# A change to a kernel

A Trainium2 kernel in raw Bass. Each change is traced through the code before it is run; then its result is given, and at the end why.

## The inputs

From the reference program:

~~~python
D_MODEL = 1024
BATCH = 1
SEQ = 512
DEPTH = 1
CHUNK = 64
EPS = 1e-6
FFN_DIM = 2816
GLA_HEADS = 4
GLA_DK = D_MODEL // 2
GLA_DV = D_MODEL
GLA_HK = GLA_DK // GLA_HEADS
GLA_HV = GLA_DV // GLA_HEADS
GLA_GK_RANK = 16
GLA_GATE_NORM = 16.0
SSM_D_INNER = 2 * D_MODEL
SSM_HEADDIM = 64
SSM_HEADS = SSM_D_INNER // SSM_HEADDIM
SSM_GROUPS = 8
SSM_HPG = SSM_HEADS // SSM_GROUPS
SSM_DSTATE = 128
SSM_CONV = 4
SSM_CONV_DIM = SSM_D_INNER + 2 * SSM_GROUPS * SSM_DSTATE
ATT_HEADS = 16
ATT_HD = D_MODEL // ATT_HEADS
ATT_W = ATT_HEADS * ATT_HD
ATT_LEFT_CHUNKS = 8
ATT_MAX_REL = 256
N_BRANCH = 3
IN_SIZES = (GLA_DK, GLA_DK, GLA_DV, GLA_DV, GLA_GK_RANK, SSM_D_INNER, SSM_CONV_DIM, SSM_HEADS, ATT_W, ATT_W, ATT_W, N_BRANCH * D_MODEL)
N_IN = sum(IN_SIZES)
kernel_name = 'hybrid_gla_ssd_chunkattn_macaron'
F32 = jnp.float32
~~~

The reference program's inputs, by name, type and shape:

~~~text
x: float32 [1, 512, 1024]
ffn1_norm: float32 [1, 1024]
ffn1_w_gate: float32 [1, 1024, 2816]
ffn1_w_up: float32 [1, 1024, 2816]
ffn1_w_down: float32 [1, 2816, 1024]
mix_norm: float32 [1, 1024]
w_in: float32 [1, 1024, 15408]
gla_w_gk: float32 [1, 16, 512]
gla_b_gk: float32 [1, 512]
gla_norm: float32 [1, 256]
ssm_conv_w: float32 [1, 4, 4096]
ssm_conv_b: float32 [1, 4096]
ssm_dt_bias: float32 [1, 32]
ssm_A_log: float32 [1, 32]
ssm_D: float32 [1, 32]
ssm_norm: float32 [1, 2048]
attn_rel_bias: float32 [1, 513, 16]
gate_bias: float32 [1, 3072]
w_branch_gla: float32 [1, 1024, 1024]
w_branch_ssm: float32 [1, 2048, 1024]
w_branch_attn: float32 [1, 1024, 1024]
w_out: float32 [1, 1024, 1024]
ffn2_norm: float32 [1, 1024]
ffn2_w_gate: float32 [1, 1024, 2816]
ffn2_w_up: float32 [1, 1024, 2816]
ffn2_w_down: float32 [1, 2816, 1024]
final_norm: float32 [1024]
~~~

## The kernel

This version passes the check below. Parts that the changes do not touch are left out, as marked.

~~~python
from contextlib import ExitStack
import numpy as np
import concourse.bass as bass
from concourse import mybir
F32 = mybir.dt.float32
F32R = mybir.dt.float32r
ALU = mybir.AluOpType
ACT = mybir.ActivationFunctionType
P = 128
T = 512
D = 1024
KT = D // P
FFN = 2816
FT = FFN // P
TT = T // P
CH = 64
NCH = T // CH
HG = 4
NG = 8
HPG = 4
HS = NG * HPG
# ... lines 22 to 51 left out
C_DTB = C_ALOG + HS
NCST = C_DTB + HS
# ... lines 54 to 57 left out
        return At(self.k + d, self.i, self.per)
    @property
    def value(self):
        return self.k + self.per * self.i if self.per else self.k
    @property
    def slot(self):
        return self.k % RING
    @property
    def turn(self):
        return self.k // RING + ((self.per // RING) * self.i if self.per else 0)
    @property
    def free(self):
        return self.turn + 1
    @property
    def read(self):
        return self.turn + 2
ROUND = {
    "scalar": {
        "conv_begun": 4, "conv_tanh": 4, "x_copied": 1, "b_copied": 1, "decay_exp": 1, "z_tanh": 2,
        "ssm_squares": 4, "ssm_hi": 2,
        "gla_exp": 1, "gla_kt_copied": 1, "gla_r_tanh": 2, "gla_squares": 4, "gla_hi": 2,
# ... lines 79 to 91 stand in the diff
        "gla_a_done": 1, "gla_kt_turned": 1, "gla_u_done": 2, "gla_o_done": 1, "gla_turned": 1,
        "att_s": 4, "att_turned": 4, "att_pv": 4, "att_o_turned": 1,
    },
}
PER = {name: k for sems in ROUND.values() for name, k in sems.items()}
def after(name, r, j=0):
    return PER[name] * (r + 1) + j + 1
def last(name, r):
    return PER[name] * (r + 1) + PER[name] if not isinstance(r, int) or r >= 0 else PER[name]
def build(nc, a, out):
    ctx = ExitStack()
    with ctx:
        def sb(name, shape, dt=F32, stack=None):
            return (stack or ctx).enter_context(nc.sbuf_tensor(name, shape, dt))
        h = sb("h", [P, KT, T])
        UH = sb("UH", [P, KT, T], F32R)
        UL = sb("UL", [P, KT, T], F32R)
        RAW = sb("RAW", [P, RING, SLAB])
        WH = sb("WH", [P, RING, SLAB], F32R)
        WL = sb("WL", [P, RING, SLAB], F32R)
        cst = sb("cst", [P, NCST])
        half_gate_bias = sb("half_gate_bias", [P, 3 * KT])
        ident = sb("ident", [P, P])
        ones = sb("ones", [P, P])
        after_s = sb("after_s", [P, P])
        upto_t = sb("upto_t", [P, P])
        causal = sb("causal", [P, CH])
        minus_half = sb("minus_half", [P, TT])
# ... lines 120 to 131 stand in the diff
        rms = sb("rms", [P, T])
        r = ExitStack()
        acc = sb("acc", [P, T], F32, r)
        acc_pool = sb("acc_pool", [P, T], F32, r)
        sq_pool = sb("sq_pool", [P, T], F32, r)
        sq = sb("sq", [P, 2, T], F32, r)
        diag = sb("diag", [P, TT, P], F32, r)
        HH = sb("HH", [P, FT, T], F32R, r)
        HL = sb("HL", [P, FT, T], F32R, r)
        hid = sb("hid", [P, RING, T], F32, r)
        r.close()
        r = ExitStack()
        SH = sb("SH", [P, 2 * NG, T], F32R, r)
        SL = sb("SL", [P, 2 * NG, T], F32R, r)
        w = ExitStack()
        XT = sb("XT", [P, 2, T], F32, w)
        BT = sb("BT", [P, T], F32, w)
        CT = sb("CT", [P, T], F32, w)
        CV = sb("CV", [P, 2, T], F32, w)
        TH = sb("TH", [P, 2, T], F32, w)
        ZS = sb("ZS", [P, TT, 256], F32, w)
        prep = ExitStack()
        dtv = sb("dtv", [P, T], F32, prep)
        dtw = sb("dtw", [P, 6, P], F32, prep)
        prep.close()
        XDT = sb("XDT", [P, TT, 256], F32, w)
# ... lines 158 to 163 stand in the diff
        ST = sb("ST", [P, 256], F32, w)
# ... lines 165 to 170 stand in the diff
        GH = sb("GH", [P, KT, T], F32R, r)
        GL = sb("GL", [P, KT, T], F32R, r)
        w = ExitStack()
        KK = sb("KK", [P, TT, P], F32, w)
        GV = sb("GV", [P, TT, 256], F32, w)
        GR = sb("GR", [P, TT, 256], F32, w)
        GTH = sb("GTH", [P, 2, T], F32, w)
        GA = sb("GA", [P, TT, CH], F32, w)
        GS = sb("GS", [P, NCH, 256], F32, w)
        GO = sb("GO", [P, TT, 256], F32, w)
        EL = sb("EL", [P, NCH], F32, w)
        gss4 = sb("gss4", [P, TT], F32, w)
        gla_dump = sb("gla_dump", [P, 256], F32, w)
        w.close()
        AH = sb("AH", [P, KT, T], F32R, r)
        AL = sb("AL", [P, KT, T], F32R, r)
        merged = sb("merged", [P, KT, T], F32, r)
        w = ExitStack()
        BB = sb("BB", [P, HG, T], F32, w)
        EX = sb("EX", [P, 4, T], F32, w)
# ... lines 191 to 197 left out
        w.close()
        w = ExitStack()
        AQ, AK = [None, None], [None, None]
# ... lines 201 to 213 left out
        w.close()
        w = ExitStack()
        MH = sb("MH", [P, KT, T], F32R, w)
        ML = sb("ML", [P, KT, T], F32R, w)
        w.close()
        r.close()
        G = ctx.enter_context(nc.psum_tensor("G", [P, 3, T], F32))
        I01 = ctx.enter_context(nc.psum_tensor("I01", [P, 2 * T], F32))
        I2 = ctx.enter_context(nc.psum_tensor("I2", [P, T], F32))
        I34 = ctx.enter_context(nc.psum_tensor("I34", [P, 2 * T], F32))
        sems = {}
# ... lines 225 to 244 left out
        dt_act, dt_dve, dt_pe, dt_pool = sem("dt_act"), sem("dt_dve"), sem("dt_pe"), sem("dt_pool")
# ... lines 246 to 252 left out
        def inc(ins, name):
            return ins.then_inc(sems[name], 1)
        HID0, GATE0, RES0 = 2, 1, 2
        def update(c):
            bank, k = c % 2, c // 2 % 2
            return (I01, I34)[c // 4][:, bank * T + k * 256:bank * T + (k + 1) * 256]
        def bc(ap, n):
            return ap.unsqueeze(len(ap.shape)).to_broadcast(list(ap.shape) + [n])
        def over_tiles(ap):
            return ap.unsqueeze(1).to_broadcast([P, TT, HS])
        block = ctx.enter_context(nc.Block())
        @block.sync
        def _(sp):
# ... lines 266 to 276 left out
            sp.wait_ge(consts, N_CONSTS)
# ... lines 278 to 281 left out
                    n = At(j, i, RING)
                    sp.wait_ge(split_lo, n.value - (RING - 1))
                    load(n)
            for n in range(N_SLABS // RING * RING, N_SLABS):
                sp.wait_ge(split_lo, n - (RING - 1))
                load(At(n))
        @block.gpsimd
        def _(pool):
            for name, k in ROUND["gpsimd"].items():
                pool.sem_inc(sems[name], k)
            step = [0]
            def link(ins):
                step[0] += 1
                ins.then_inc(consts, 1)
                pool.wait_ge(consts, step[0])
            link(nc.gpsimd.memset(ones[:], 1.0))
            link(nc.gpsimd.memset(minus_half[:], -0.5))
            link(nc.gpsimd.memset(wgk_raw, 0.0))
            link(nc.gpsimd.memset(ident[:], 0.0))
            link(nc.gpsimd.affine_select(out=ident[:], in_=ident[:], compare_op=ALU.not_equal, fill=1.0, base=0,
                                         pattern=[[-1, P]], channel_multiplier=1))
# ... lines 303 to 308 stand in the diff
            link(nc.gpsimd.tensor_copy(causal[0:CH, :], upto_t[0:CH, 0:CH]))
            link(nc.gpsimd.tensor_copy(causal[CH:P, :], upto_t[CH:P, CH:P]))
            assert step[0] == N_CONSTS
# ... lines 312 to 317 stand in the diff
                d = ggrp[:, 2:6].unsqueeze(1).unsqueeze(3).to_broadcast([P, TT, HPG, CH])
                x4 = XD[:].rearrange("p j (r c) -> p j r c", r=HPG)
                inc(nc.gpsimd.tensor_tensor(x4, x4, d, ALU.mult), "xd_ready")
                pool.wait_ge(sems["ssm_var"], after("ssm_var", g))
                inc(nc.gpsimd.tensor_tensor(rstd4[:], var4[:], minus_half[:], ALU.pow), "ssm_rstd")
            def gla(hd):
                pool.wait_ge(sems["gla_var"], after("gla_var", hd))
                inc(nc.gpsimd.tensor_tensor(rstd4[:], var4[:], minus_half[:], ALU.pow), "gla_rstd")
            def ffn(f):
                def tile(ft, t):
                    pool.wait_ge(gate_ready, FT * f + ft + 1)
                    nc.gpsimd.tensor_tensor(hid[:, t, :], hid[:, t, :], rms[:], ALU.mult).then_inc(gate_rms, 1)
                tile(0, 0)
                with pool.Fori(0, FT // 3) as i:
                    for t in range(3):
                        tile(3 * i + t + 1, (t + 1) % 3)
            def dt_softplus():
                step = [0]
                def link(ins):
                    step[0] += 1
                    ins.then_inc(dt_pool, 1)
                    pool.wait_ge(dt_pool, step[0])
                g = nc.gpsimd
                v, low, e, s, z2, z = (dtw[:, k, :] for k in range(6))
                dt = SC[:, 4:8, :].rearrange("p j h -> p (j h)")
                pool.wait_ge(dt_act, 1)
                pool.wait_ge(dt_dve, 4)
                link(g.tensor_tensor(z, e, z, ALU.mult))
                link(g.tensor_tensor(z2, z, z, ALU.mult))
                link(g.tensor_scalar(s, z2, 1.0 / 17, 1.0 / 15, ALU.mult, ALU.add))
                for odd in (13, 11, 9, 7, 5, 3):
                    link(g.tensor_tensor(s, s, z2, ALU.mult))
                    link(g.tensor_scalar(s, s, 1.0 / odd, None, ALU.add))
                link(g.tensor_tensor(s, s, z2, ALU.mult))
                link(g.tensor_scalar(s, s, 2.0, 2.0, ALU.mult, ALU.add))
                link(g.tensor_tensor(s, s, z, ALU.mult))
                link(g.tensor_scalar(low, v, 0.0, None, ALU.max))
                link(g.tensor_tensor(dt, s, low, ALU.add))
                pool.wait_ge(dt_act, 2)
                link(g.tensor_scalar(s, dt, -1.0, None, ALU.mult))
# ... lines 358 to 363 stand in the diff
                    pool.wait_ge(pool_squared, 2 * m - 1)
                dst = sq_pool if m else acc_pool
                nc.gpsimd.tensor_tensor(dst[:], h[:, m, :], h[:, m, :], ALU.mult).then_inc(pool_squared, 1)
                if m:
                    pool.wait_ge(pool_squared, 2 * m)
                    nc.gpsimd.tensor_tensor(acc_pool[:], acc_pool[:], sq_pool[:], ALU.add).then_inc(pool_squared, 1)
            norm(0)
            pool.wait_ge(wgk_landed, 3 * 16)
            nc.gpsimd.tensor_copy(WGK[:], wgk_raw).then_inc(wgk_split, 1)
            pool.wait_ge(wgk_split, 1)
            nc.gpsimd.tensor_tensor(WGK[32:64, :], wgk_raw[32:64, :], WGK[32:64, :].bitcast(F32),
                                    ALU.subtract).then_inc(wgk_split, 1)
            pool.wait_ge(wgk_split, 2)
            ffn(0)
            norm(1)
            for m in range(KT):
                pool.wait_ge(uh_ready, 16 + m + 1)
                nc.gpsimd.tensor_tensor(UL[:, m, :], ut[:, m % 3, :], UH[:, m, :].bitcast(F32),
# ... lines 382 to 387 stand in the diff
            pool.wait_ge(gk_pool, 1)
            nc.gpsimd.memset(RM[:].rearrange("p (c t) -> p c t", t=CH)[:, :, 0:1], 0.0).then_inc(gk_pool, 1)
            for hd in range(HG - 1):
                gla(hd)
            k_last = At(W_GLA + 6 * (HG - 1) + 3)
            pool.wait_ge(g_free[k_last.slot], k_last.read)
            for s in range(2):
                nc.gpsimd.memset(bias[0:CH, s, T - CH:T], MASKED).then_inc(bias_masked, 1)
            gla(HG - 1)
            norm(2)
            ffn(1)
            norm(3)
        @block.tensor
        def _(pe):
            for name, k in ROUND["tensor"].items():
                pe.sem_inc(sems[name], k)
            mm = nc.tensor.matmul
            def need_slab(n):
                pe.wait_ge(split_lo, n.value + 1)
            def blocks(dst, n, k0, k1, RH, RL, begin, end):
                ins = None
                for which, (W, R) in enumerate(((WH, RH), (WH, RL), (WL, RH))):
                    for k in range(k0, k1):
                        ins = mm(dst, W[:, n.slot, (k - k0) * P:(k - k0 + 1) * P], R[:, k, :],
# ... lines 412 to 414 left out
            def fm(dst, n, RH, RL):
                need_slab(n)
                blocks(dst, n, 0, KT, RH, RL, True, True).then_inc(slab_done, 1)
            def fm_piece(dst, n, RH, RL, piece):
# ... lines 419 to 422 left out
                for k in range(k0, k0 + 4):
                    ins = mm(dst, W[:, n.slot, k * P:(k + 1) * P], R[:, k, :], start=piece == 0 and k == 0,
# ... lines 425 to 427 left out
            def fm_fresh(dst, n, stage, source=(UH, UL, uh_ready, ul_ready)):
                RH, RL, hi_ready, lo_ready = source
                need_slab(n)
                for k in range(KT):
                    pe.wait_ge(hi_ready, 8 * stage + k + 1)
                    mm(dst, WH[:, n.slot, k * P:(k + 1) * P], RH[:, k, :], start=k == 0, stop=False)
                    mm(dst, WL[:, n.slot, k * P:(k + 1) * P], RH[:, k, :], start=False, stop=False)
                    pe.wait_ge(lo_ready, 8 * stage + k + 1)
                    ins = mm(dst, WH[:, n.slot, k * P:(k + 1) * P], RL[:, k, :], start=False, stop=k == KT - 1)
                ins.then_inc(slab_done, 1)
            def fm_by_tile(dst, n):
                need_slab(n)
                for k in range(KT):
                    for which, (W, R) in enumerate(((WH, UH), (WH, UL), (WL, UH))):
                        ins = mm(dst, W[:, n.slot, k * P:(k + 1) * P], R[:, k, :],
                                 start=which == 0 and k == 0, stop=which == 2 and k == KT - 1)
                    ins.then_inc(raw_read if k < KT - 1 else slab_done, 1)
            def tm_tile(n, wn, j, thirds=range(3)):
# ... lines 446 to 448 left out
                dst = G[:, (wn + j // 2).slot, (j % 2) * 256:(j % 2 + 1) * 256]
                for which in thirds:
                    U, W = ((UH, WH), (UL, WH), (UH, WL))[which]
                    for k in range(KT):
                        ins = mm(dst, U[:, k, j * P:(j + 1) * P],
# ... lines 454 to 461 left out
            def norm_total(k):
                pe.wait_ge(acc_updated, RES0 + 8 * k + 8)
                if k == 0:
                    pe.wait_ge(consts, N_CONSTS)
                    pe.wait_ge(pool_squared, 2 * POOL_SQUARES - 1)
                for j in range(TT):
                    if k == 0:
                        mm(I2[:, j:j + 1], acc_pool[:, j * P:(j + 1) * P], ones[:, 0:1], start=True, stop=False)
                    ins = mm(I2[:, j:j + 1], acc[:, j * P:(j + 1) * P], ones[:, 0:1], start=k > 0, stop=True)
                ins.then_inc(norm_sums, 1)
            def norm_spread(k):
                pe.wait_ge(norm_diag, k + 1)
                mm(I34[:, 0:T], ones[:], diag[:].rearrange("p j t -> p (j t)"), start=True,
# ... lines 475 to 508 left out
                    ins = nc.tensor.transpose(I01[:, j * 32:(j + 1) * 32], dtv[LR_ROWS:P, j * P:(j + 1) * P],
                                              ident[LR_ROWS:P, LR_ROWS:P])
                ins.then_inc(dt_pe, 1)
            def dt_sums():
                pe.wait_ge(dt_pool, DA_READY)
                da = SC[:, 0:4, :].rearrange("p j h -> p (j h)")
                mm(I01[:, T:T + 128], upto_t[:], da, start=True, stop=True)
                mm(I01[:, T + 128:T + 256], after_s[:], da, start=True, stop=True)
                for c in range(NCH):
                    dst = I2[:, 32 * (c // 2):32 * (c // 2) + 32] if c % 2 else \
                        I01[:, T + 256 + 16 * c:T + 288 + 16 * c]
                    ins = mm(dst, ones[half(c), :], SC[half(c), c // 2, :], start=True, stop=True)
                ins.then_inc(dt_pe, 1)
            def ssm_turn(g):
                pe.wait_ge(sems["conv_done"], last("conv_done", g))
                pe.wait_ge(sems["ssm_lo"], last("ssm_lo", g - 1))
                pe.wait_ge(sems["cb_masked"], last("cb_masked", g - 1))
                for j in range(TT):
                    for f in range(2):
                        nc.tensor.transpose(I01[:, j * 256 + f * P:j * 256 + (f + 1) * P],
                                            XT[:, f, j * P:(j + 1) * P], ident[:])
# ... lines 530 to 540 stand in the diff
                for c in range(NCH):
                    ins = mm(I2[half(c), (c // 2) * CH:(c // 2 + 1) * CH], BT[:, c * CH:(c + 1) * CH],
                             CT[:, c * CH:(c + 1) * CH], start=True, stop=True)
                inc(ins, "cb_done")
                pe.wait_ge(sems["xte_ready"], after("xte_ready", g))
                pe.wait_ge(sems["x_copied"], after("x_copied", g))
                for c in range(4):
                    ins = mm(update(c), BK[half(c), c // 2, :], XTE[half(c), c // 2, :],
                             start=True, stop=True)
                inc(ins, "u_done")
                pe.wait_ge(sems["decay_exp"], after("decay_exp", g))
                for c in range(4, 7):
                    ins = mm(update(c), BK[half(c), c // 2, :], XTE[half(c), c // 2, :],
                             start=True, stop=True)
                inc(ins, "u_done")
            def ssm_intra():
                for c in range(NCH):
                    j, s = c // 2, half(c)
                    for rr in range(HPG):
                        ins = mm(I01[s, j * 256 + rr * CH:j * 256 + (rr + 1) * CH], M[s, j, rr, :],
                                 XDT[s, j, rr * CH:(rr + 1) * CH], start=True, stop=True)
                inc(ins, "intra_done")
            def ssm_inter(g):
                pe.wait_ge(sems["m_ready"], after("m_ready", g))
                pe.wait_ge(sems["ssm_chain"], last("ssm_chain", g))
                for c in range(NCH):
                    ins = mm(I34[half(c), (c // 2) * 256:(c // 2 + 1) * 256], CT[:, c * CH:(c + 1) * CH],
                             SS[:, c, :], start=True, stop=True)
                inc(ins, "inter_done")
            def turn_back(src, dst, ready, g, done):
                pe.wait_ge(sems[ready], last(ready, g))
                for f in range(2):
                    for j in range(TT):
                        ins = nc.tensor.transpose(dst[:, f * T + j * P:f * T + (j + 1) * P],
# ... lines 575 to 600 left out
            def output_part(n, wn, k0, k1, RH, RL, begin, end, block0=0):
                for which, (W, R) in enumerate(((WH, RH), (WH, RL), (WL, RH))):
                    for k in range(k0, k1):
                        b = block0 + k - k0
                        ins = mm(G[:, wn.slot, :], W[:, n.slot, b * P:(b + 1) * P], R[:, k, :],
# ... lines 606 to 650 left out
            for hd in range(HG):
                dst = (I01[:, 0:T], I01[:, T:], I34[:, 0:T], I34[:, T:])[hd]
                ins = mm(dst, WGK[:, hd * P:(hd + 1) * P], LR[:], start=True, stop=True)
# ... lines 654 to 662 left out
            def gla_a(hd):
                pe.wait_ge(sems["gla_qh"], after("gla_qh", hd))
                bank_read(At(W_GLA + 6 * hd + 3))
                for c in range(NCH):
                    ins = mm(I2[half(c), (c // 2) * CH:(c // 2 + 1) * CH], KH[:, c * CH:(c + 1) * CH],
# ... lines 668 to 670 left out
                for j in range(TT):
                    ins = nc.tensor.transpose(I34[:, j * P:(j + 1) * P], KT_[:, j * P:(j + 1) * P], ident[:])
                inc(ins, "gla_kt_turned")
            def gla_u(hd):
# ... lines 675 to 678 left out
                for c in range(4):
                    ins = mm(update(c), KK[half(c), c // 2, :], GV[half(c), c // 2, :],
                             start=True, stop=True)
                inc(ins, "gla_u_done")
                for c in range(4, 7):
                    ins = mm(update(c), KK[half(c), c // 2, :], GV[half(c), c // 2, :],
                             start=True, stop=True)
                inc(ins, "gla_u_done")
            def gla_o(hd):
# ... lines 688 to 690 left out
                for c in range(NCH):
                    j, s = c // 2, half(c)
                    dst = I01[s, j * 256:(j + 1) * 256]
                    mm(dst, GA[s, j, :], GV[s, j, :], start=True, stop=False)
                    ins = mm(dst, QT[:, c * CH:(c + 1) * CH], GS[:, c, :], start=False, stop=True)
# ... lines 696 to 699 left out
            for hd in range(HG - 1):
                project(At(N_GLA + 6 * (hd + 1)), At(W_GLA + 6 * (hd + 1)), GLA_KINDS, {
                    0: lambda: gla_a(hd), 1: lambda: gla_u(hd), 4: lambda: gla_o(hd),
                    8: lambda: turn_back(GO, I34, "gla_o_ready", hd, "gla_turned")})
            def att_s(q, e):
# ... lines 705 to 711 left out
                for i in (3, 2, 0, 1):
                    dst = {3: I01[:, 0:512], 2: I01[:, 512:896], 0: I01[:, 896:1024], 1: I2[:, 0:256]}[i]
                    ins = mm(dst, AQ[par][s, f, i * P:(i + 1) * P], AK[par][s, f, 0:(i + 1) * P],
                             start=True, stop=True)
                inc(ins, "att_s")
            def att_turn(q, e):
# ... lines 718 to 725 left out
                for i in range(TT):
                    for b in range(i + 1):
                        col = PT_OFF[b] + (i - b) * P
                        dst = I34[:, col:col + P] if b != 2 else I2[:, 256 + (i - b) * P:256 + (i - b + 1) * P]
                        ins = nc.tensor.transpose(dst, PR[:, P_OFF[i] + b * P:P_OFF[i] + (b + 1) * P], ident[:])
                inc(ins, "att_turned")
            def att_pv(q, e):
# ... lines 733 to 737 left out
                for i in range(TT):
                    for b in range(i + 1):
                        col = PT_OFF[b] + (i - b) * P
                        ins = mm(I01[:, i * CH:(i + 1) * CH], PT[:, col:col + P], AV[:, b, e * CH:(e + 1) * CH],
# ... lines 742 to 761 left out
            for begin, end, then in (
                    (0, 6, lambda: gla_a(hd)), (6, 10, lambda: gla_u(hd)), (10, 18, lambda: gla_o(hd)),
                    (18, 28, lambda: turn_back(GO, I34, "gla_o_ready", hd, "gla_turned"))):
# ... lines 765 to 775 left out
            for q in range(NQ):
# ... lines 777 to 783 left out
                turn_back(AO, I34, "att_o", q, "att_o_turned")
# ... lines 785 to 802 left out
        def _(act):
# ... lines 804 to 867 left out
            def dt_exp():
                act.wait_ge(dt_dve, DT_ABS)
                A(dtw[:, 2, :], dtw[:, 1, :], ACT.Exp, scale=-1.0).then_inc(dt_act, 1)
                A(minus_a[:], cst[:, C_ALOG:C_ALOG + HS], ACT.Exp).then_inc(dt_act, 1)
            def decay_exps():
                act.wait_ge(dt_pe, 2)
                flat = SC[:].rearrange("p r h -> p (r h)")
                A(flat[:, 12 * HS:16 * HS], I01[:, T:T + 128], ACT.Exp).then_inc(dt_act, 1)
                A(flat[:, 8 * HS:12 * HS], I01[:, T + 128:T + 256], ACT.Exp).then_inc(dt_act, 1)
                for odd, src in enumerate((I01[:, T + 256:T + 384], I2[:, 0:128])):
                    A(SC[:, 16 + odd:24:2, :], src.rearrange("p (c h) -> p c h", h=HS), ACT.Exp).then_inc(dt_act, 1)
            def conv_begin(p, t, n, wn):
# ... lines 880 to 884 left out
                act.wait_ge(sems["conv_const"], after("conv_const", p))
# ... lines 886 to 902 left out
            def ssm_copy_exp(g):
# ... lines 904 to 909 left out
                inc(A(M[:].rearrange("p j r t -> p (j r t)"), I34[:], ACT.Exp), "decay_exp")
            def squares(src, dump, dst, name, g):
                for j in range(TT):
                    act.wait_ge(sems[name], after(name, g, j - 1))
                    inc(A(dump[:], src(j), ACT.Square, accum_out=dst[:, j:j + 1]), name)
# ... lines 915 to 941 left out
            for m in range(KT):
# ... lines 943 to 946 left out
                nc.scalar.copy(UH[:, m, :], ut[:, m % 3, :]).then_inc(uh_ready, 1)
# ... lines 948 to 1012 left out
            def gla_proj(p, n, wn, inner):
# ... lines 1014 to 1017 left out
                if inner is not None:
                    act.wait_ge(sems["gla_kt_turned"], after("gla_kt_turned", inner))
                    inc(nc.scalar.copy(KK[:].rearrange("p j c -> p (j c)"), I34[:, 0:T]), "gla_kt_copied")
# ... lines 1021 to 1037 left out
                if inner is not None:
                    evict_hi(I34, GH, 2 * inner, gla_norm_cols, "gla_turned", inner, "gla_hi")
# ... lines 1040 to 1052 left out
            def att_out(q, t, n, wn):
# ... lines 1054 to 1056 left out
                dst = (AQ, AK)[kind][par][:, f, :]
                if kind == 0:
                    ins = nc.scalar.mul(dst, G[:, (wn + t).slot, :], ATT_SCALE)
                else:
                    ins = nc.scalar.copy(dst, G[:, (wn + t).slot, :])
# ... lines 1062 to 1077 left out
            def att_pt(q, e):
                act.wait_ge(sems["att_turned"], after("att_turned", q, e))
                act.wait_ge(sems["att_pv"], after("att_pv", q, e - 1))
                inc(nc.scalar.copy(PT[:, 0:T], I34[:, 0:T]), "att_pt_a")
# ... lines 1082 to 1087 left out
            inc(nc.scalar.copy(KK[:].rearrange("p j c -> p (j c)"), I34[:, 0:T]), "gla_kt_copied")
# ... lines 1089 to 1096 left out
            evict_hi(I34, GH, 2 * hd, gla_norm_cols, "gla_turned", hd, "gla_hi")
# ... lines 1098 to 1110 left out
            for q in range(NQ):
# ... lines 1112 to 1130 left out
                evict_hi(I34, AH, 2 * q, (1.0, 1.0), "att_o_turned", q, "att_hi")
# ... lines 1132 to 1145 left out
        def _(dve):
# ... lines 1147 to 1155 left out
            def lo(n):
# ... lines 1157 to 1159 left out
                V.tensor_tensor(WL[:, n.slot, :], RAW[:, n.slot, :], WH[:, n.slot, :].bitcast(F32),
                                ALU.subtract).then_inc(split_lo, 1)
# ... lines 1162 to 1168 left out
            def raw_lo(m, stage):
                dve.wait_ge(uh_ready, 8 * stage + m + 1)
                col = (C_N1, C_NM, None, C_N2)[stage]
                V.scalar_tensor_tensor(tile_of(UL, m), tile_of(h, m), cst[:, bass.ds(col + m, 1)],
                                       tile_of(UH, m).bitcast(F32), ALU.mult, ALU.subtract).then_inc(ul_ready, 1)
            def norm_rms(k):
# ... lines 1175 to 1177 left out
                V.tensor_tensor(diag[:], ident[:].unsqueeze(1).to_broadcast([P, TT, P]), bc(rstd4[:], P),
                                ALU.mult).then_inc(norm_diag, 1)
            def take_rms(k):
                dve.wait_ge(norm_bc, k + 1)
                V.tensor_copy(rms[:], I34[:, 0:T]).then_inc(rms_ready, 1)
# ... lines 1183 to 1187 left out
            def ffn(f):
                n0, nd = (N_FFN1, N_DOWN1) if f == 0 else (N_FFN2, N_DOWN2)
                def tile(ft, n, t):
# ... lines 1191 to 1203 left out
                    V.tensor_tensor(tile_of(HL, ft), hid[:, t, :], tile_of(HH, ft).bitcast(F32),
                                    ALU.subtract).then_inc(hl_ready, 1)
# ... lines 1206 to 1225 left out
            def dt_logits():
                v, size = dtw[:, 0, :], dtw[:, 1, :]
                dve.wait_ge(dt_pe, 1)
                V.tensor_tensor(v.rearrange("p (j h) -> p j h", h=HS),
                                I01[:, 0:128].rearrange("p (j h) -> p j h", h=HS),
                                over_tiles(cst[:, C_DTB:C_DTB + HS]), ALU.add).then_inc(dt_dve, 1)
# ... lines 1232 to 1238 left out
            def dt_to_end():
                dve.wait_ge(dt_act, 6)
                te = SC[:, 8:12, :].rearrange("p j h -> p (j h)")
                V.tensor_tensor(te, te, SC[:, 4:8, :].rearrange("p j h -> p (j h)"), ALU.mult).then_inc(dt_dve, 1)
# ... lines 1243 to 1247 left out
            def norm_mixer():
                def scaled(m):
                    if m >= 3:
                        dve.wait_ge(ul_ready, 16 + m - 2)
                    V.scalar_tensor_tensor(ut[:, m % 3, :], h[:, m, :], cst[:, C_NM + m:C_NM + m + 1], rms[:],
                                           ALU.mult, ALU.mult).then_inc(ut_ready, 1)
                n, wn = At(N_SSM), At(W_SSM)
                norm_rms(1)
                lo(At(N_SMALL + 3))
                conv_consts(0)
                take_rms(1)
                V.tensor_tensor(dtv[:], G[:, 0, :], rms[:], ALU.mult).then_inc(g_free[0], 1)
                scaled(0)
                scaled(1)
                raw_evict(0, n, wn)
                lo(At(N_SMALL + 4))
                for m in range(2, KT):
                    scaled(m)
                    if m < 5:
                        conv_taps(0, 0, n, wn, (m - 1,))
                raw_evict(1, n + 1, wn + 1)
                lo(At(N_SMALL + 5))
            def conv_consts(p):
                dve.wait_ge(sems["conv_begun"], last("conv_begun", p - 1))
                inc(V.tensor_scalar(gconv[:], cst[:, bass.ds(C_CONV + 20 * p, 20)], 0.5, None, ALU.mult), "conv_const")
                dve.wait_ge(sems["conv_const"], after("conv_const", p))
            def group_scalars(g):
# ... lines 1275 to 1283 stand in the diff
                inc(V.tensor_copy(ggrp[:], cst[:, bass.ds(C_GRP + 6 * g, 6)]), "group_norm")
            taps_n = [0]
            taps_base = [0]
            def conv_taps(p, t, n, wn, taps_back=(1, 2, 3)):
                raw = isinstance(p, int) and t < 2
                cv, src = CV[:, t % 2, :], XT[:, t, :] if raw else G[:, wn.slot, :]
                dve.wait_ge(sems["conv_begun"], after("conv_begun", p, t))
                for back in taps_back:
                    ins = V.scalar_tensor_tensor(cv[:, back:T], src[:, 0:T - back],
                                                 gconv[:, 5 * t + 3 - back:5 * t + 4 - back], cv[:, back:T],
                                                 ALU.mult, ALU.add)
                    if back < 3:
                        ins.then_inc(taps, 1)
                        taps_n[0] += 1
                        dve.wait_ge(taps, taps_base[0] + taps_n[0])
                if back == 3:
                    ins.then_inc(raw_taps if raw else g_free[wn.slot], 1)
            def conv_silu(p, t):
                dve.wait_ge(sems["conv_tanh"], after("conv_tanh", p, t))
                if t < 3:
                    dve.wait_ge(sems["cb_done" if t == 2 else "xb_turned"],
# ... lines 1305 to 1307 left out
                dst = (XT[:, 0, :], XT[:, 1, :], BT[:], CT[:])[t]
                inc(V.scalar_tensor_tensor(dst, TH[:, t % 2, :], 1.0, CV[:, t % 2, :], ALU.add, ALU.mult), "conv_done")
# ... lines 1310 to 1315 left out
            def rows(k):
                return bc(gsc[:, 4 * k:4 * k + 4, :].rearrange("p j r -> p (j r)"), CH)
            def heads(ap):
                return ap.rearrange("p (q c) -> p q c", c=CH)
            def ssm_x(g):
                dve.wait_ge(sems["x_copied"], after("x_copied", g))
                dve.wait_ge(sems["intra_done"], last("intra_done", g - 1))
                inc(V.tensor_tensor(XDT[:].rearrange("p j (r c) -> p (j r) c", c=CH), heads(XD[:].rearrange("p j c -> p (j c)")), rows(1),
                                    ALU.mult), "xdt_ready")
                inc(V.tensor_tensor(XTE[:].rearrange("p j (r c) -> p (j r) c", c=CH), heads(XD[:].rearrange("p j c -> p (j c)")), rows(2),
                                    ALU.mult), "xte_ready")
            def ssm_m(g):
                dve.wait_ge(sems["cb_done"], after("cb_done", g))
                inc(V.tensor_tensor(CBM[:], I2[:, 0:256].rearrange("p (j t) -> p j t", t=CH),
                                    causal[:].unsqueeze(1).to_broadcast([P, TT, CH]), ALU.mult), "cb_masked")
                dve.wait_ge(sems["cb_masked"], after("cb_masked", g))
                dve.wait_ge(sems["decay_exp"], after("decay_exp", g))
                inc(V.tensor_tensor(M[:], M[:], CBM[:].unsqueeze(2).to_broadcast([P, TT, HPG, CH]), ALU.mult),
                    "m_ready")
            def ssm_chain(g):
# ... lines 1336 to 1338 left out
                for c in range(7):
# ... lines 1340 to 1344 left out
                    else:
                        dve.wait_ge(sems["ssm_chain"], after("ssm_chain", g, k - 1))
                        inc(V.tensor_tensor(heads(ST[:]), heads(SS[:, c, :]), bc(gsc[:, 16 + c, :], CH), ALU.mult),
# ... lines 1348 to 1352 left out
                assert k == PER["ssm_chain"]
            def ssm_y(g):
# ... lines 1355 to 1357 left out
                inc(V.tensor_tensor(heads(yf), heads(I34[:]), rows(3), ALU.mult), "ssm_y")
                dve.wait_ge(sems["ssm_y"], after("ssm_y", g, 0))
                dve.wait_ge(sems["intra_done"], after("intra_done", g))
                inc(V.tensor_tensor(yf, yf, I01[:], ALU.add), "ssm_y")
                dve.wait_ge(sems["ssm_y"], after("ssm_y", g, 1))
                dve.wait_ge(sems["xd_ready"], after("xd_ready", g))
# ... lines 1364 to 1366 left out
            def ssm_scale(g):
                dve.wait_ge(sems["ssm_squares"], last("ssm_squares", g))
                inc(V.tensor_scalar(var4[:], ss4[:], 1.0 / 256, 4 * EPS, ALU.mult, ALU.add), "ssm_var")
                dve.wait_ge(sems["ssm_rstd"], last("ssm_rstd", g))
                for j in range(TT):
                    inc(V.tensor_scalar(Y[:, j, :], Y[:, j, :], rstd4[:, j:j + 1], None, ALU.mult), "ssm_scaled")
            def evict_lo(src, dH, dL, k0, scale, hi_name, g, name):
                for f in range(2):
                    dve.wait_ge(sems[hi_name], after(hi_name, g, f))
                    inc(V.scalar_tensor_tensor(tile_of(dL, k0 + f), src[:, f * T:(f + 1) * T], scale[f],
                                               tile_of(dH, k0 + f).bitcast(F32), ALU.mult, ALU.subtract), name)
            def take_output(wn, gate_wn, n, slot, nt):
                dve.wait_ge(g_free[gate_wn.slot], gate_wn.read)
                dve.wait_ge(slab_done, n.value + 1)
                dst = gate_th[:, slot, :] if nt is None else tile_of(merged, nt)
                V.scalar_tensor_tensor(dst, gate_th[:, slot, :], 1.0, G[:, wn.slot, :],
                                       ALU.add, ALU.mult).then_inc(g_free[wn.slot], 1)
            def merge2_part(nt, kind, n, wn, gate_wn):
# ... lines 1385 to 1391 left out
                if kind == 3:
                    dve.wait_ge(mh_ready, nt + 1)
                    V.scalar_tensor_tensor(tile_of(ML, nt), tile_of(merged, nt), 0.5, tile_of(MH, nt).bitcast(F32),
                                           ALU.mult, ALU.subtract).then_inc(ml_ready, 1)
# ... lines 1396 to 1408 left out
            for m in range(POOL_SQUARES, KT):
                accumulate(m, 0, m % 2)
            lo(At(2))
            dve.wait_ge(consts, N_CONSTS)
            ffn(0)
            norm_mixer()
            def ssm_first():
                n, wn = At(N_SSM), At(W_SSM)
                dt_logits()
                conv_silu(0, 0)
                conv_taps(0, 1, n + 1, wn + 1)
                dt_reciprocal()
                conv_taps(0, 2, n + 2, wn + 2)
                lo(n + 5)
                conv_silu(0, 1)
                conv_silu(0, 2)
                conv_taps(0, 3, n + 3, wn + 3)
                lo(n + 6)
                conv_silu(0, 3)
                dve.wait_ge(lr_split, 1)
                V.tensor_tensor(LR[64:LR_ROWS, :], dtv[64:LR_ROWS, :], LR[64:LR_ROWS, :].bitcast(F32),
                                ALU.subtract).then_inc(lr_ready, 1)
                dt_to_end()
                group_scalars(0)
                z_silu(0, wn + 4)
                lo(n + 7)
                lo(n + 8)
            def ssm_round(p, n, wn, inner):
                conv_consts(p)
                group_norm(inner)
                for t in range(4):
                    conv_taps(p, t, n + t, wn + t)
                    lo(n + t + 3)
                    if t == 0:
                        ssm_x(inner)
                    if t == 1:
                        ssm_m(inner)
                        ssm_chain(inner)
                    if t == 3:
                        ssm_y(inner)
                    conv_silu(p, t)
                ssm_scale(inner)
                z_silu(p, wn + 4)
                lo(n + 7)
                evict_lo(I01, SH, SL, 2 * inner, ssm_norm_cols, "ssm_hi", inner, "ssm_lo")
                group_scalars(p)
# ... lines 1455 to 1464 left out
            group_norm(g)
# ... lines 1466 to 1480 left out
            for hd in range(HG):
                src = (I01[:, 0:T], I01[:, T:], I34[:, 0:T], I34[:, T:])[hd]
# ... lines 1483 to 1494 left out
            assert k == GK_EVICTED
            dve.wait_ge(gk_pool, 2)
            for hd in range(HG):
                dve.wait_ge(gk_act, 2 * hd + 2)
                V.scalar_tensor_tensor(TB[:, hd % 2, :], BB[:, hd, :], 0.0, EX[:, hd, :], ALU.min,
                                       ALU.subtract).then_inc(gk_dve, 1)
# ... lines 1501 to 1508 left out
            def gla_proj(p, n, wn, inner):
                dve.wait_ge(sems["gla_exp"], last("gla_exp", p - 1))
                b3 = chunks(BB[:, p, :])
                inc(V.tensor_tensor(chunks(TB[:, 0, :]), b3, bc(b3[:, :, CH // 2], CH), ALU.subtract), "gla_t")
                inc(V.tensor_tensor(chunks(TB[:, 1, :]), bc(b3[:, :, CH - 1], CH), b3, ALU.subtract), "gla_t")
# ... lines 1514 to 1539 left out
                if inner is not None:
                    evict_lo(I34, GH, GL, 2 * inner, gla_norm_cols, "gla_hi", inner, "gla_lo")
            def gla_a_chain(hd):
                dve.wait_ge(sems["gla_a_done"], after("gla_a_done", hd))
                inc(V.tensor_tensor(GA[:], I2[:, 0:256].rearrange("p (j t) -> p j t", t=CH),
                                    causal[:].unsqueeze(1).to_broadcast([P, TT, CH]), ALU.mult), "gla_a_masked")
# ... lines 1546 to 1552 left out
            def gla_out(hd):
                dve.wait_ge(sems["gla_squares"], last("gla_squares", hd))
                inc(V.tensor_scalar(var4[:], gss4[:], 4.0 / 256, 4 * EPS, ALU.mult, ALU.add), "gla_var")
                dve.wait_ge(sems["gla_rstd"], last("gla_rstd", hd))
# ... lines 1557 to 1578 left out
            def att_pt(q, e):
# ... lines 1580 to 1584 left out
                inc(V.tensor_copy(PT[:, T:2 * T], I34[:, T:2 * T]), "att_pt_b")
                inc(V.tensor_copy(PT[:, 2 * T:2 * T + 256], I2[:, 256:512]), "att_pt_b")
            def att_out(q, e):
# ... lines 1588 to 1591 left out
                inc(V.tensor_tensor(AO[:, :, e * CH:(e + 1) * CH],
                                    I01[:, 0:256].rearrange("p (j c) -> p j c", c=CH), bc(rc[:], CH), ALU.mult),
# ... lines 1594 to 1601 left out
            evict_lo(I34, GH, GL, 2 * hd, gla_norm_cols, "gla_hi", hd, "gla_lo")
            lo(At(N_ATT + 7))
            lo(At(N_ATT + 8))
            for q in range(NQ):
                n = At(N_ATT + 6 * (q + 1))
                for e in range(4):
                    att_score(q, e)
                    if q and e == 0:
                        evict_lo(I34, AH, AL, 2 * q - 2, (1.0, 1.0), "att_hi", q - 1, "att_lo")
# ... lines 1611 to 1619 left out
                if q + 1 < NQ:
                    lo(n + 7)
                    lo(n + 8)
                else:
                    merge2_head(4)
            evict_lo(I34, AH, AL, 2 * NQ - 2, (1.0, 1.0), "att_hi", NQ - 1, "att_lo")
            for k in range(5, 8):
                merge2_head(k)
            with dve.Fori(0, 2) as i:
                for k in range(12):
                    wn = At(W_MERGE2 + 8 + k, i, 12)
                    merge2_part(3 * i + k // 4 + 2, k % 4, At(N_MERGE2 + 8 + k, i, 12), wn, wn + (-(k % 2)))
            clear_acc(2)
            for m in range(KT):
                residual(m, 2, At(N_OUT + m), m % 2, 1.0)
                raw_lo(m, 3)
                lo(At(N_OUT + m + 3))
                accumulate(m, 2, m % 2)
            ffn(1)
            norm_rms(3)
            dve.wait_ge(norm_bc, 4)
# ... lines 1641 to 1648 stand in the diff
PT_OFF = {0: 0, 1: 512, 3: 896, 2: 1024}
MAX_REL = 256
def fm_slabs(w):
    k = w.shape[0] // P
    return np.ascontiguousarray(w.reshape(k, P, -1, P).transpose(2, 1, 0, 3)).reshape(-1, P, k * P)
def tm_slabs(w):
    t = w.reshape(2, 4, P, -1, 256).transpose(3, 0, 2, 1, 4)
    return np.ascontiguousarray(t).reshape(-1, P, SLAB)
def down_slabs(w):
    t = fm_slabs(w)
    out = np.zeros((t.shape[0], 3, P, SLAB), np.float32)
    for c, (k0, k1) in enumerate(DOWN_K):
        out[:, c, :, 0:(k1 - k0) * P] = t[:, :, k0 * P:k1 * P]
    return out.reshape(-1, P, SLAB)
def interleave(*parts):
    return np.concatenate(parts, axis=1).reshape(-1, P, SLAB)
def lay_out(i):
    sizes = (512, 512, 1024, 1024, 16, 2048, 4096, 32, 1024, 1024, 1024, 3072)
    ends = np.cumsum(sizes)
    win = i["w_in"][0]
    q, k, v, r, lr, z, xbc, dt, aq, ak, av, gates = (win[:, e - s:e] for s, e in zip(sizes, ends))
# ... lines 1670 to 1698 left out
    assert slabs.shape[0] == N_SLABS, slabs.shape
# ... lines 1700 to 1712 left out
    for g in range(NG):
# ... lines 1714 to 1716 left out
        cst[:, C_GRP + 6 * g + 2:C_GRP + 6 * g + 6] = i["ssm_D"][0][None, HPG * g:HPG * g + HPG]
# ... lines 1718 to 1735 left out
~~~

## The check

Each version is built for the chip and then run in the instruction-level simulator with its race detector on. The run must end, and the outputs must be finite and agree with the reference within bounds. A version can fail by a data race, a semaphore race, a deadlock, NaN or inf, wrong values, a read of memory that it has not written, or a refusal by the build. The simulator fills memory that was never written with NaN and refuses most reads of bytes that still belong to an earlier tile.

## Change 1, to the kernel above

~~~diff
--- before.py
+++ after.py
@@ -79,13 +79,13 @@
         "att_p": 4, "att_pt_a": 4, "att_hi": 2,
     },
     "vector": {
-        "conv_const": 1, "group_const": 1, "group_norm": 1, "da_masked": 1, "xdt_ready": 1, "xte_ready": 1, "cb_masked": 1,
+        "conv_const": 1, "group_const": 1, "group_norm": 1, "da_hi_masked": 1, "xdt_ready": 1, "xte_ready": 1, "cb_masked": 1,
         "m_ready": 1, "conv_done": 4, "ssm_chain": 13, "ssm_y": 4, "ssm_var": 1, "ssm_scaled": 4, "ssm_lo": 2,
         "gla_t": 2, "gla_qh": 1, "gla_qt": 1, "gla_kh": 1, "gla_a_masked": 1, "gla_chain": 7, "gla_var": 1,
         "gla_o_ready": 4, "gla_lo": 2,
         "att_scored": 16, "att_neg": 4, "att_recip": 4, "att_pt_b": 8, "att_o": 4, "att_lo": 2,
     },
-    "gpsimd": {"xd_ready": 1, "ssm_rstd": 1, "gla_rstd": 1},
+    "gpsimd": {"da_lo_masked": 1, "xd_ready": 1, "ssm_rstd": 1, "gla_rstd": 1},
     "tensor": {
         "xb_turned": 1, "seg_done": 1, "cb_done": 1, "u_done": 2, "intra_done": 1, "inter_done": 1,
         "ssm_turned": 1,
@@ -120,12 +120,16 @@
         LR = sb("LR", [LR_ROWS, T], F32R)
         var4 = sb("var4", [P, TT])
         rstd4 = sb("rstd4", [P, TT])
-        SC = sb("SC", [P, 24, HS])
+        SC = sb("SC", [P, 32, HS])
         gconv = sb("gconv", [P, 20])
         ggrp = sb("ggrp", [P, 6])
-        gsc = sb("gsc", [P, 24, HPG])
+        gsc = sb("gsc", [P, 32, HPG])
         minus_a = sb("minus_a", [P, HS])
-        ut = sb("ut", [P, 3, T])
+        early = ExitStack()
+        ut = sb("ut", [P, 3, T], F32, early)
+        early.close()
+        sb("first_gate", [P, T])
+        MSH = sb("MSH", [P, 2 * T], F32R)
         gate_th = ut
         wgk_raw = ut[0:LR_ROWS, 2, :]
         WGK = sb("WGK", [LR_ROWS, 512], F32R)
@@ -158,6 +162,9 @@
         XTE = sb("XTE", [P, TT, 256], F32, w)
         XD = sb("XD", [P, TT, 256], F32, w)
         BK = sb("BK", [P, TT, P], F32, w)
+        prep = ExitStack()
+        MSL = sb("MSL", [P, 2 * T], F32R, prep)
+        prep.close()
         M = sb("M", [P, TT, HPG, CH], F32, w)
         CBM = sb("CBM", [P, TT, CH], F32, w)
         SS = sb("SS", [P, NCH, 256], F32, w)
@@ -165,6 +172,8 @@
         Y = sb("Y", [P, TT, 256], F32, w)
         ssm_dump = sb("ssm_dump", [P, 256], F32, w)
         ss4 = sb("ss4", [P, TT], F32, w)
+        after_r = sb("after_r", [P, P], F32R, w)
+        DAH = sb("DAH", [P, TT * HS], F32R, w)
         w.close()
         r.close()
         r = ExitStack()
@@ -303,6 +312,7 @@
             link(nc.gpsimd.affine_select(out=after_s[:], in_=ones[:], compare_op=ALU.is_gt, fill=0.0, base=0,
                                          pattern=[[-1, P]], channel_multiplier=1))
             link(nc.gpsimd.memset(after_s[CH:P, 0:CH], 0.0))
+            link(nc.gpsimd.tensor_copy(after_r[:], after_s[:]))
             link(nc.gpsimd.affine_select(out=upto_t[:], in_=ones[:], compare_op=ALU.is_ge, fill=0.0, base=0,
                                          pattern=[[1, P]], channel_multiplier=-1))
             link(nc.gpsimd.memset(upto_t[0:CH, CH:P], 0.0))
@@ -312,6 +322,13 @@
             def norm(k):
                 pool.wait_ge(norm_var, k + 1)
                 nc.gpsimd.tensor_tensor(rstd4[:], var4[:], minus_half[:], ALU.pow).then_inc(norm_rstd, 1)
+            def da_lo(g):
+                pool.wait_ge(sems["group_const"], after("group_const", g))
+                pool.wait_ge(sems["intra_done"], last("intra_done", g - 1))
+                inc(nc.gpsimd.tensor_tensor(MSL[:].rearrange("p (q t) -> p q t", t=CH),
+                                            bc(gsc[:, 28:32, :].rearrange("p j r -> p (j r)"), CH),
+                                            causal[:].unsqueeze(1).to_broadcast([P, TT * HPG, CH]), ALU.mult),
+                    "da_lo_masked")
             def ssm(g):
                 pool.wait_ge(sems["xte_ready"], after("xte_ready", g))
                 pool.wait_ge(sems["group_norm"], after("group_norm", g))
@@ -358,6 +375,12 @@
                 link(g.tensor_tensor(SC[:, 0:4, :], s.rearrange("p (j h) -> p j h", h=HS), over_tiles(minus_a[:]),
                                      ALU.mult))
                 assert step[0] == DA_READY, step
+                da = SC[:, 0:4, :].rearrange("p j h -> p (j h)")
+                link(g.tensor_copy(DAH[:], da))
+                link(g.tensor_copy(SC[:, 24:28, :].rearrange("p j h -> p (j h)"), DAH[:].bitcast(F32)))
+                link(g.tensor_tensor(SC[:, 28:32, :].rearrange("p j h -> p (j h)"), da, DAH[:].bitcast(F32),
+                                     ALU.subtract))
+                assert step[0] == DA_SPLIT, step
             for m in range(POOL_SQUARES):
                 pool.wait_ge(x_landed[m // 2], 16)
                 if m:
@@ -382,6 +405,7 @@
                                         ALU.subtract).then_inc(ul_ready, 1)
             dt_softplus()
             with pool.Fori(0, NG) as i:
+                da_lo(i)
                 ssm(i)
             pool.wait_ge(sems["ssm_lo"], last("ssm_lo", NG - 1))
             nc.gpsimd.memset(RM[:], 1.0).then_inc(gk_pool, 1)
@@ -530,11 +554,13 @@
                 for j in range(TT):
                     ins = nc.tensor.transpose(I2[:, j * P:(j + 1) * P], BT[:, j * P:(j + 1) * P], ident[:])
                 inc(ins, "xb_turned")
-                pe.wait_ge(sems["da_masked"], last("da_masked", g))
+                pe.wait_ge(sems["da_hi_masked"], last("da_hi_masked", g))
+                pe.wait_ge(sems["da_lo_masked"], last("da_lo_masked", g))
                 pe.wait_ge(sems["ssm_y"], after("ssm_y", g - 1, 0))
-                rhs = M[:].rearrange("p j r t -> p (j r t)")
                 for s in range(2):
-                    ins = mm(I34[:, s * T:(s + 1) * T], after_s[:], rhs[:, s * T:(s + 1) * T], start=True, stop=True)
+                    dst = I34[:, s * T:(s + 1) * T]
+                    mm(dst, after_r[:], MSH[:, s * T:(s + 1) * T], start=True, stop=False)
+                    ins = mm(dst, after_r[:], MSL[:, s * T:(s + 1) * T], start=False, stop=True)
                 inc(ins, "seg_done")
             def ssm_cb_u(g):
                 pe.wait_ge(sems["b_copied"], after("b_copied", g))
@@ -1275,9 +1301,9 @@
                 inc(V.tensor_copy(gsc[:], SC[:, :, bass.ds(HPG * g, HPG)]), "group_const")
                 dve.wait_ge(sems["group_const"], after("group_const", g))
                 dve.wait_ge(sems["intra_done"], last("intra_done", g - 1))
-                da = gsc[:, 0:4, :].rearrange("p j r -> p (j r)")
-                inc(V.tensor_tensor(M[:].rearrange("p j r t -> p (j r) t"), bc(da, CH),
-                                    causal[:].unsqueeze(1).to_broadcast([P, TT * HPG, CH]), ALU.mult), "da_masked")
+                da = gsc[:, 24:28, :].rearrange("p j r -> p (j r)")
+                inc(V.tensor_tensor(MSH[:].rearrange("p (q t) -> p q t", t=CH), bc(da, CH),
+                                    causal[:].unsqueeze(1).to_broadcast([P, TT * HPG, CH]), ALU.mult), "da_hi_masked")
             def group_norm(g):
                 dve.wait_ge(sems["ssm_hi"], last("ssm_hi", g - 1))
                 dve.wait_ge(sems["ssm_lo"], last("ssm_lo", g - 1))
@@ -1641,8 +1667,9 @@
             for m in range(KT):
                 V.scalar_tensor_tensor(h[:, m, :], h[:, m, :], cst[:, C_NF + m:C_NF + m + 1], I34[:, 0:T],
                                        ALU.mult, ALU.mult).then_inc(out_ready, 1)
-N_CONSTS = 11
+N_CONSTS = 12
 DT_ABS, DA_READY = 2, 22
+DA_SPLIT = DA_READY + 3
 POOL_SQUARES = 4
 GK_EVICTED = 2 * HG
 P_OFF = {3: 0, 2: 512, 0: 896, 1: 1024}
~~~

### Trace

1. The diff, hunk by hunk.
- ROUND: vector `da_masked` becomes `da_hi_masked` (1); gpsimd gains `da_lo_masked` (1).
- `SC` and `gsc` grow from 24 to 32 rows. `ut` moves to a stack `early` that is closed at once; `first_gate` [P, T] and `MSH` [P, 2T] F32R follow.
- `MSL` [P, 2T] F32R on a `prep` stack closed just before `M`.
- `after_r` [P, P] and `DAH` [P, 128], both F32R, at the end of the SSM `w` stack.
- A `link` copies `after_s` into `after_r` among the constants.
- New `da_lo(g)` on GpSimd writes `MSL` from `gsc[:, 28:32]`.
- `dt_softplus` gains three links: `DAH`, `SC[:, 24:28]`, `SC[:, 28:32]`.
- The Pool loop calls `da_lo(i)` before `ssm(i)`.
- `ssm_turn` waits on both new semaphores and runs two accumulating matmuls per bank of `I34`.
- `group_scalars` writes `MSH` from `gsc[:, 24:28]`.
- `N_CONSTS` becomes 12; `DA_SPLIT` = 25.

2. Counts. The constant links are four memsets, the `ident` select, the `after_s` select and memset, the new copy, the `upto_t` select and memset, and two `causal` copies: 12, which matches `N_CONSTS`. `DA_READY` = 22 plus three links is 25 = `DA_SPLIT`. Both asserts hold.

3. `ut`, `first_gate`, `MSH`. `ut` is 3 × 512 × 4 = 6144 bytes per partition. After `early.close()`, `first_gate` (2048 bytes) and `MSH` (4096 bytes) take the same 6144 bytes, so `MSH` lies on `ut[:, 1:3, :]`. Are the uses apart? `wgk_raw = ut[0:LR_ROWS, 2, :]` is last read before `pool.wait_ge(wgk_split, 2)`. The last reads of `ut` in the mixer norm are Pool's `UL` subtractions and Act's `UH` copies, and each subtraction waits `uh_ready >= 16 + m + 1`. `dt_softplus` follows on Pool. The first `MSH` write is in `group_scalars(0)`, after `dt_to_end` waits `dt_act >= 6`; that follows `dt_pe >= 2` and `dt_pool >= 22`. Each of those links waits on its own completion, and they are Pool compute issued after the `UL` subtractions, so `dt_pool` 22 covers the subtractions too and the `ut` side is settled. The later `gate_th` writes are partly left out, so that side is not settled from the printed lines.

4. `MSL` over `M`. `MSL` is 1024 × 4 = 4096 bytes and `M` is 4 × 4 × 64 × 4 = 4096 bytes, so they share bytes exactly. For g = 0, `da_lo` waits `group_const >= after = 2` and `intra_done >= last(-1) = 1`, met by the opening `sem_inc`. For g = 3 the values are 5 and 4; for g = 7, 9 and 8. `intra_done` at `last(g - 1)` follows the PE's reads of `M` in `ssm_intra` of the previous group, so that write-after-read is closed. The `Exp` into `M` must follow `seg_done`; its waits are in lines 904 to 909, left out.

5. Deadlock on Pool? The order is `da_lo(0)`, `ssm(0)`, `da_lo(1)`. `ssm(0)` ends by waiting `ssm_var(0)`, which the DVE raises in `ssm_scale(0)`, before `group_scalars(1)`. `da_lo(1)` needs `group_const(1)`, raised after that. `ssm_turn(1)` needs `da_lo_masked >= 3`, and nothing `da_lo(1)` waits on comes from `ssm_turn(1)`. No cycle appears.

6. `gsc` reuse. `da_lo(g)` reads `gsc`, and `group_scalars(g + 1)` overwrites it. The DVE passes `ssm_rstd >= last(g)` in `ssm_scale(g)` first, and `m_ready(g)` needs `decay_exp(g)`, an `Exp` of the segment sums, which come after `da_lo_masked(g)`. The chain holds provided the hidden wait of step 4 is on `seg_done`.

7. `SC[:, 24:32]` against the DVE. Pool writes these rows at `dt_pool` 24 and 25. The copy `V.tensor_copy(gsc[:], SC[:, :, bass.ds(HPG * g, HPG)])` now reads all 32 rows. What orders it after 25? The diff adds no use of `DA_SPLIT` beyond the assert. The printed chain is `dt_pool >= DA_READY` (22) in `dt_sums`, then `dt_pe >= 2`, `dt_act >= 6`, `dt_to_end`, `group_scalars(0)`. That covers link 22 only. The first line of `group_scalars` is not printed, but it is unchanged and so cannot name `DA_SPLIT`. Links 23 to 25 are unordered against the DVE read: a data race in `group_scalars(0)`, unless that unseen line closes it.

8. `after_r`: who writes it, and when? It is written once, at constant link 8, at the start of the kernel. Its place is not on `ctx` but on `w`, inside the second `r` region. The first `r` region (`acc` through `hid`) was closed earlier, so both start at one base. Offsets in KiB per partition for the first region: `acc` 0–2, `acc_pool` 2–4, `sq_pool` 4–6, `sq` 6–10, `diag` 10–12, `HH` 12–56 (22 × 2), `HL` 56–100, `hid` from 100.

9. The second region: `SH` 0–32, `SL` 32–64, `XT` 64–68, `BT` –70, `CT` –72, `CV` –76, `TH` –80, `ZS` –84, `XDT` –88, `XTE` –92, `XD` –96, `BK` –98, `M` –102, `CBM` –103, `SS` –111 (8 × 256 × 4 bytes), `ST` –112, `Y` –116, `ssm_dump` –117, `ss4` 16 bytes, then `after_r` (512 bytes) and `DAH` (512 bytes), ending near 118.

10. Does that overlap `hid`? `hid` is `RING` × 2 KiB. `G` has 3 slots indexed by `wn.slot`, and Pool's `ffn` indexes `hid` by `(t + 1) % 3`, so `RING` is 3 and `hid` spans 100–106. `after_r` at 117 lies above it, so `ffn(0)` does not overwrite it. The third region (`GH`, `GL`, `AH`, `AL`, `merged`, 80 KiB plus `w`) is used after the SSM. This suspicion closes. The second region already reached 117 and grows by 1 KiB, `SC` by 1024 bytes and `gsc` by 128; the total cannot be formed, since `SLAB` and several tensors are left out.

11. Operands. `after_r`, `MSH` and `MSL` are all F32R and in SBUF. Each bank gets `start=True` and then one accumulation of 512 columns, as the Trainium skill's page "PSUM — Partial Sum Buffer" requires; each is closed before the next bank opens. Pool touches only SBUF. `DAH` holds the rounded part, rows 24:28 copy it and rows 28:32 hold the remainder, so the two products sum to the old one. `M` is declared after `MSL` on the same bytes and `MSL` is written under its own name before each read at `da_lo_masked`.

12. Weighing. The counts, the cycle check, `after_r` and the numerics close. Steps 3 and 4 rest partly on unseen lines. Step 7 is a missing edge on the printed lines: the DVE's copy of `SC` rows 24:32 is tied to `dt_pool` 22, while the writes come at 24 and 25. The three Pool links are short beside the PE, Act and DVE chain, so the bytes are probably written in time and an unwritten read is less likely than a report from the detector. The forecast is a data race at `group_scalars(0)`.

Verdict before the run: it fails with a data race (chance of passing: 10 in 100).

### Result

The version failed with a data race.

~~~text
RaceCondition: Single-core race (core 0)
READ(SC) without proper synchronization with prior op WRITE(SC) which is Pool instruction #82, but this READ is only synchronized with Pool instructions through #80.
Prior Instruction I-245 :  PL TensorCopy wait:S[dt_pool]>=23 out=[dt.float32@SC_set+768:[[1024, 128], [1, 128]]] in=[dt.float32@DAH_set:[[128, 128], [1, 128]]]  update:S[dt_pool]++1
Current Instruction I-7856 : DVE TensorCopy wait:S[dt_dve]>=6 out=[dt.float32@gsc_set:[[128, 128], [1, 128]]] in=[dt.float32@SC_set:[[1024, 128], [32, 32], [1, 4]]]  update:S[group_const]++1
~~~

## Trying a fix

Step 7 found it: DVE's `gsc` copy reads `SC` rows 24:32, ordered only through Pool #80, while #82 writes from `SC_set+768`, row 24. A repair must order DVE after `DA_SPLIT`; `dt_to_end` does so once, before every group's copy.

~~~diff
--- before.py
+++ after.py
@@ -1264,4 +1264,5 @@
                 V.reciprocal(dtw[:, 5, :], dtw[:, 3, :]).then_inc(dt_dve, 1)
             def dt_to_end():
+                dve.wait_ge(dt_pool, DA_SPLIT)
                 dve.wait_ge(dt_act, 6)
                 te = SC[:, 8:12, :].rearrange("p j h -> p (j h)")
~~~

The wait for 25 counts all three new links, so both row blocks are complete before DVE copies them. Those links wait only on Pool's own increments, so no cycle arises, and no printed increment of `dt_pool` follows 25. Remaining risk lies in faults hidden so far: the reuse of `ut` by `MSH`, of `M` by `MSL`, and the unseen space total. The printed waits make a pass likely. Chance of passing: 84 in 100.

The patched version passed the check.

The run confirms that waiting for `DA_SPLIT` removes the reported race and that no further fault shows in the check; the patched version was not run on a chip. The patch cures the fault and keeps the whole change. It gives up the overlap of the `te` product in `dt_to_end` with links 23 to 25, a product that does not need them. A wait inside `group_scalars`, ahead of the copy into `gsc`, would also serve, but would be repeated for each group.

## Why change 1 failed

The rule, from the Trainium skill's "Trainium Architecture — The Big Picture": engines run in parallel and synchronize only through semaphores, so a cross-engine read needs an ordering that reaches its writer. Before the change, link 22 was Pool's last write to `SC`, and the chain from `DA_READY` through PE and Act covered it. On a chip the same hazard exists: an early copy would pass stale rows into `MSH` and `MSL`; whether timing hides it was not run.

The trace in hindsight. Step 7 decided the case, and its chain and its counts hold. One statement in it is false: it calls the first line of `group_scalars` unprinted, but `def group_scalars(g):` is line 1274 and the diff hunk starts at line 1275 with the copy into `gsc`. That copy is the first line, and no wait stands before it in the function, so the reservation about an unseen line was needless.

Steps 3, 4 and 6 rested partly on left-out lines (`ut` under `MSH`, the `Exp` into `M` over `MSL`, reuse of `gsc`), and step 10 inferred `RING` = 3 and formed no space total. The patched version keeps all of these and passes, so the build and the simulator accept them. The trace named no second fault, and the run showed none.

To carry over. When a change appends writes to a tensor after the semaphore count that consumers wait for, check that every reader of the new bytes is ordered after the writes it reads; a reader whose slice (such as `SC[:, :, ...]`) widens with the tensor is easy to miss, since its own line does not change. A new constant like `DA_SPLIT` that appears only in an assert and in no wait can be a sign of a missing edge; it is none where another ordering already reaches the writes.
